# A change to a kernel

A Trainium2 kernel in Tile. Each change is traced through the code before it is run; then its result is given, and at the end why.

## The inputs

From the reference program:

~~~python
D_MODEL = 1024
BATCH = 1
SEQ = 512
DEPTH = 2
N_HEADS = 16
HEAD_DIM = D_MODEL // N_HEADS
N_MIXERS = 2
GRID_W = 64
NA_ROWS = 8
NA_COLS = 16
DIL_GROUPS = ((128, 1), (512, 4), (2048, 16))
N_GROUPS = len(DIL_GROUPS)
BAND_BLOCK = 128
D_FF = -(-8 * D_MODEL // (3 * 256)) * 256
RMS_EPS = 1e-6
NEG_INF = -1e30
N_A_LAYERS = (DEPTH + 1) // 2
N_B_LAYERS = DEPTH // 2
kernel_name = "hybrid_natten_dilated_encoder"
_drawn_inputs = setup_inputs
def setup_inputs(seed: int = 0) -> dict:
    key = jax.random.key(seed)
    ks = jax.random.split(key, 14)
    d = D_MODEL
    def w(k, shape, fan_in):
        return jax.random.normal(k, shape, jnp.float32) * fan_in ** -0.5
    def gain(k):
        return 1.0 + 0.02 * jax.random.normal(k, (DEPTH, d), jnp.float32)
    return {
        "x": jax.random.normal(ks[0], (BATCH, SEQ, d), jnp.float32),
        "norm_mix_pre": gain(ks[1]),
        "norm_mix_post": gain(ks[2]),
        "norm_ffn_pre": gain(ks[3]),
        "norm_ffn_post": gain(ks[4]),
        "na_w_qkv": w(ks[5], (N_A_LAYERS, d, 3 * d), d),
        "na_w_o": w(ks[6], (N_A_LAYERS, d, d), d),
        "na_rpb": 0.5 * jax.random.normal(ks[7], (N_A_LAYERS, N_HEADS, 2 * NA_ROWS - 1, 2 * NA_COLS - 1), jnp.float32),
        "dil_w_qkv": w(ks[8], (N_B_LAYERS, d, N_GROUPS * 3 * d), d),
        "dil_w_o": w(ks[9], (N_B_LAYERS, d, d), d),
        "ffn_w_gate": w(ks[10], (DEPTH, d, D_FF), d),
        "ffn_w_up": w(ks[11], (DEPTH, d, D_FF), d),
        "ffn_w_down": w(ks[12], (DEPTH, D_FF, d), D_FF),
    }
def setup_inputs(seed=0):
    import zlib
    import numpy as np
    out = dict(_drawn_inputs(seed))
    spreads = {}
    factors = {'norm_ffn_post': 3.418}
    for name, (base, spread) in spreads.items():
        noise = np.random.default_rng([zlib.crc32(name.encode()), seed]).standard_normal(out[name].shape)
        drawn = base * np.exp(spread * noise) if base else spread * noise
        out[name] = __import__('jax').numpy.asarray(drawn.astype(out[name].dtype))
    for name, factor in factors.items():
        out[name] = (out[name] * factor).astype(out[name].dtype)
    return out
~~~

## The kernel

This version passes the check below.

~~~python
from contextlib import ExitStack
import numpy as np
import concourse.bass as bass
import concourse.tile as tile
from concourse import mybir
from concourse._compat import with_exitstack
from concourse.masks import make_identity
F32 = mybir.dt.float32
F32R = mybir.dt.float32r
AF = mybir.ActivationFunctionType
ALU = mybir.AluOpType
P = 128
SEQ = 512
D = 1024
KD = D // P
NT = SEQ // P
HEADS = 16
HD = 64
PAIRS = HEADS // 2
FT = 22
COLS = 64
ROWS = 8
EPS = 1e-6
NEG = -1e30
BIG = 3.0e38
SLOPES = [float(np.float32(2.0) ** np.float32(-8.0 * (h + 1) / HEADS)) for h in range(HEADS)]
@with_exitstack
def encoder_kernel(ctx: ExitStack, tc: tile.TileContext, a: dict, out: bass.AP):
    nc = tc.nc
    act, dve, pool, pe = nc.scalar, nc.vector, nc.gpsimd, nc.tensor
    cpool = ctx.enter_context(tc.tile_pool(name="cpool", bufs=1))
    wpool = ctx.enter_context(tc.tile_pool(name="wpool", bufs=5))
    spool = ctx.enter_context(tc.tile_pool(name="spool", bufs=1))
    psum = ctx.enter_context(tc.tile_pool(name="psum", bufs=8, space=bass.MemoryType.PSUM))
    dpool = ctx.enter_context(tc.tile_pool(name="dpool", bufs=1, space=bass.MemoryType.DRAM))
    ident = cpool.tile([P, P], F32, name="ident")
    make_identity(nc, ident)
    mhalf = cpool.tile([P, 1], F32, name="mhalf")
    dve.memset(mhalf, -0.5)
    xh = cpool.tile([P, KD, 64 + SEQ], F32R, name="xh")
    xl = cpool.tile([P, KD, 64 + SEQ], F32R, name="xl")
    spill = [dpool.tile([NT, P, D], F32, name=f"spill{i}") for i in range(3)]
    def bank(name):
        return psum.tile([P, 512], F32, tag="b", name=name)
    def big(ep, name):
        return ep.tile([P, D], F32, tag="big", name=name, bufs=4)
    def small(name, n=1):
        return spool.tile([P, n], F32, tag=f"small{n}", name=name, bufs=16)
    def unit(src, name):
        raw = wpool.tile([P, D], F32, tag="raw", name=f"r_{name}", bufs=3)
        nc.sync.dma_start(raw, src)
        h = wpool.tile([P, D], F32R, tag="wh", name=f"h_{name}")
        l = wpool.tile([P, D], F32R, tag="wl", name=f"l_{name}")
        act.activation(h, raw, AF.Copy)
        dve.tensor_sub(l, raw, h.bitcast(F32))
        return h, l
    def mm3(o, s, m, start, stop):
        pe.matmul(o, s[0], m[1], start=start, stop=False, skip_group_check=True)
        pe.matmul(o, s[1], m[0], start=False, stop=False, skip_group_check=True)
        pe.matmul(o, s[0], m[0], start=False, stop=stop, skip_group_check=True)
    def both(hl, *ix):
        return hl[0][ix], hl[1][ix]
    X = (xh, xl)
    ALL = slice(None)
    def proj_T(o, u, t0, t1, first=64):
        for k in range(KD):
            mm3(o[:, t0:t1], both(u, ALL, slice(k * P, (k + 1) * P)),
                both(X, ALL, k, slice(first + t0, first + t1)), k == 0, k == KD - 1)
    def gain(ep, row, name):
        g = ep.tile([P, D], F32, tag="gain", name=name, bufs=2)
        nc.gpsimd.dma_start(g, bass.AP(tensor=row.tensor, offset=row.offset, ap=[[0, P], [1, D]]))
        return g
    def rstd_of(m0, m1, name):
        v = small(f"v_{name}")
        if m1 is None:
            dve.tensor_scalar(v, m0, EPS, None, op0=ALU.add)
        else:
            dve.tensor_scalar(v, m0, m1, EPS, op0=ALU.add, op1=ALU.add)
        r = small(f"rs_{name}")
        pool.tensor_tensor(r, v, mhalf, op=ALU.pow)
        return r
    def prenorm(ep, x, g, t, name, wrap=False):
        h = big(ep, f"hn_{name}")
        m = small(f"m_{name}")
        act.activation(h, x, AF.Square, scale=1.0 / 32.0, accum_out=m)
        r = rstd_of(m, None, name)
        dve.scalar_tensor_tensor(h, x, r, g, op0=ALU.mult, op1=ALU.mult)
        for hf in range(2):
            p = bank(f"tr_{name}_{hf}")
            for k in range(4):
                pe.transpose(p[:, k * P:(k + 1) * P], h[:, (4 * hf + k) * P:(4 * hf + k + 1) * P], ident)
            p3 = p.rearrange("p (k t) -> p k t", k=4)
            dst = (ALL, slice(4 * hf, 4 * hf + 4), slice(64 + t * P, 64 + (t + 1) * P))
            act.activation(xh[dst], p3, AF.Copy)
            dve.tensor_sub(xl[dst], p3, xh[dst].bitcast(F32))
            if wrap:
                ks = slice(4 * hf, 4 * hf + 4)
                act.activation(xh[:, ks, 0:64], xh[:, ks, SEQ:].bitcast(F32), AF.Copy)
                pool.tensor_copy(xl[:, ks, 0:64], xl[:, ks, SEQ:].bitcast(F32))
    def postnorm(ep, y, g, x, name):
        sq = big(ep, f"ysq_{name}")
        m0, m1 = small(f"ym0_{name}"), small(f"ym1_{name}")
        act.activation(sq[:, :512], y[0], AF.Square, scale=1.0 / 32.0, accum_out=m0)
        act.activation(sq[:, 512:], y[1], AF.Square, scale=1.0 / 32.0, accum_out=m1)
        r = rstd_of(m0, m1, "y" + name)
        for hf in range(2):
            s = slice(hf * 512, hf * 512 + 512)
            dve.scalar_tensor_tensor(sq[:, s], y[hf], r, g[:, s], op0=ALU.mult, op1=ALU.mult)
        dve.tensor_add(x, x, sq)
    def v_quarter(units, name, apool):
        u = [unit(units[kk], f"{name}{kk}") for kk in range(2)]
        vt = apool.tile([P, NT, 256], F32, tag="v", name=f"v_{name}", bufs=4)
        for t2 in range(2):
            p = bank(f"vp_{name}_{t2}")
            for tt in range(2):
                t = 2 * t2 + tt
                for k in range(KD):
                    mm3(p[:, tt * 256:(tt + 1) * 256], both(X, ALL, k, slice(64 + t * P, 64 + (t + 1) * P)),
                        both(u[k // 4], ALL, slice((k % 4) * 256, (k % 4 + 1) * 256)),
                        k == 0, k == KD - 1)
            act.activation(vt[:, 2 * t2:2 * t2 + 2, :], p.rearrange("p (t c) -> p t c", t=2), AF.Copy)
        return vt
    def proj_unit(src, name, first=64):
        u = unit(src, name)
        p = bank(f"pp_{name}")
        proj_T(p, u, 0, SEQ, first)
        return p
    def split_q(apool, p, name):
        q = apool.tile([P, 2, SEQ], F32R, tag="qk", name=f"qs_{name}", bufs=6)
        act.activation(q[0:64, 0], p[0:64], AF.Copy, scale=0.125)
        act.activation(q[64:128, 1], p[64:128], AF.Copy, scale=0.125)
        dve.scalar_tensor_tensor(q[64:128, 0], p[0:64], 0.125, q[0:64, 0].bitcast(F32),
                                 op0=ALU.mult, op1=ALU.subtract)
        dve.scalar_tensor_tensor(q[0:64, 1], p[64:128], 0.125, q[64:128, 1].bitcast(F32),
                                 op0=ALU.mult, op1=ALU.subtract)
        return q
    def split_k(apool, p, name):
        k = apool.tile([P, 2, SEQ], F32R, tag="qk", name=f"kd_{name}", bufs=6)
        kl = apool.tile([P, SEQ], F32R, tag="kl", name=f"kl_{name}", bufs=2)
        act.activation(k[0:64, 0], p[0:64], AF.Copy)
        act.activation(k[64:128, 1], p[64:128], AF.Copy)
        dve.tensor_copy(k[64:128, 0], p[0:64])
        dve.tensor_copy(k[0:64, 1], p[64:128])
        dve.tensor_sub(kl[0:64], p[0:64], k[0:64, 0].bitcast(F32))
        dve.tensor_sub(kl[64:128], p[64:128], k[64:128, 1].bitcast(F32))
        return k, kl
    def score3(o, q, kd, kl, hd, qs, ks):
        r = slice(64 * hd, 64 * hd + 64)
        pe.matmul(o, q[(ALL, hd) + qs], kd[(ALL, hd) + ks], start=True, stop=False)
        pe.matmul(o, q[(r, hd) + qs], kl[(r,) + ks], start=False, stop=True)
    def out_proj(ep, w, ots, layer, src):
        y = [bank(f"yo{layer}_{t}") for t in range(NT)]
        g1 = gain(ep, a["g_mix_post"][layer], f"gmq{layer}")
        g2 = gain(ep, a["g_ffn_pre"][layer], f"gfn{layer}")
        for kk in range(4):
            u = unit(w[0, kk], f"wo0{kk}_{layer}")
            for k2 in range(2):
                k = 2 * kk + k2
                for t in range(NT):
                    mm3(y[t], ots(k, t), both(u, ALL, slice(k2 * 512, k2 * 512 + 512)), k == 0, k == KD - 1)
        us = [unit(w[1, kk], f"wo1{kk}_{layer}") for kk in range(4)]
        for t in range(NT):
            y1 = bank(f"yo1_{t}_{layer}")
            for k in range(KD):
                mm3(y1, ots(k, t), both(us[k // 2], ALL, slice((k % 2) * 512, (k % 2) * 512 + 512)),
                    k == 0, k == KD - 1)
            x = big(ep, f"xo{layer}_{t}")
            nc.gpsimd.dma_start(x, src[t])
            postnorm(ep, (y[t], y1), g1, x, f"o{layer}_{t}")
            nc.gpsimd.dma_start(spill[2 * layer][t], x)
            prenorm(ep, x, g2, t, f"o{layer}_{t}")
    def ffn(ep, layer, apool):
        wg, wu, wd = a["wg"], a["wu"], a["wd"]
        hid = []
        def finish(f, pg, pu):
            s = ep.tile([P, 512], F32, tag="silu", name=f"s_{layer}_{f}", bufs=2)
            act.activation(s, pg, AF.Silu)
            dve.tensor_mul(s, s, pu)
            hh = apool.tile([P, 2, SEQ], F32R, tag="hid", name=f"hid_{layer}_{f}", bufs=FT)
            act.activation(hh[:, 0], s, AF.Copy)
            dve.tensor_sub(hh[:, 1], s, hh[:, 0].bitcast(F32))
            hid.append(hh)
        u, b = {}, {}
        for f in range(2):
            u[f, 0] = unit(wg[layer, f], f"g{layer}_{f}")
            u[f, 1] = unit(wu[layer, f], f"u{layer}_{f}")
            b[f, 0], b[f, 1] = bank(f"pg{layer}_{f}"), bank(f"pu{layer}_{f}")
        for hf in range(2):
            for f in range(2):
                for i in range(2):
                    proj_T(b[f, i], u[f, i], hf * 256, hf * 256 + 256)
        for f in range(2):
            finish(f, b[f, 0], b[f, 1])
        for f in range(2, FT):
            pg = proj_unit(wg[layer, f], f"g{layer}_{f}")
            pu = proj_unit(wu[layer, f], f"u{layer}_{f}")
            finish(f, pg, pu)
        y = [[bank(f"yd{layer}_{t}_{hf}") for hf in range(2)] for t in range(NT)]
        gp = gain(ep, a["g_ffn_post"][layer], f"gfp{layer}")
        if layer == 0:
            gn = gain(ep, a["g_mix_pre"][1], "gmp1")
        tail = 4
        def dmm(t, f, ud):
            for hf in range(2):
                mm3(y[t][hf], (hid[f][:, 0, t * P:(t + 1) * P], hid[f][:, 1, t * P:(t + 1) * P]),
                    both(ud, ALL, slice(hf * 512, hf * 512 + 512)), f == 0, f == FT - 1)
        for f in range(FT - tail):
            ud = unit(wd[layer, f], f"d{layer}_{f}")
            for t in range(NT):
                dmm(t, f, ud)
        uds = [unit(wd[layer, f], f"d{layer}_{f}") for f in range(FT - tail, FT)]
        for t in range(NT):
            for f in range(FT - tail, FT):
                dmm(t, f, uds[f - FT + tail])
            x = big(ep, f"xd{layer}_{t}")
            nc.gpsimd.dma_start(x, spill[2 * layer][t])
            postnorm(ep, y[t], gp, x, f"d{layer}_{t}")
            if layer == 1:
                nc.sync.dma_start(out[t], x)
            else:
                nc.gpsimd.dma_start(spill[1][t], x)
                prenorm(ep, x, gn, t, f"n{layer}_{t}")
    with tc.tile_pool(name="ep0", bufs=1) as ep:
        g0 = gain(ep, a["g_mix_pre"][0], "gmp0")
        for t in range(NT):
            x0 = big(ep, f"x0_{t}")
            nc.sync.dma_start(x0, a["x_cols"][t])
            prenorm(ep, x0, g0, t, f"a{t}", wrap=t == NT - 1)
    ropool = tc.tile_pool(name="rp0", bufs=1, side="right")
    rp = ropool.__enter__()
    rv = rp.tile([P, KD, 2, SEQ], F32R, name="ot0")
    with ExitStack() as l0:
        ap0 = l0.enter_context(tc.tile_pool(name="ap0", bufs=1))
        vq = [v_quarter(a["na_v"][qd], f"n{qd}", ap0) for qd in range(4)]
        pts = []
        for i in range(3):
            pt = ap0.tile([P, 1024], F32, name=f"pt0_{i}")
            dve.memset(pt[:, 448:576], 0.0)
            pts.append(pt)
        n_pt = 0
        for j in range(PAIRS):
            q = split_q(ap0, proj_unit(a["na_qk"][j], f"nq{j}", 0), f"n{j}")
            kd, kl = split_k(ap0, proj_unit(a["na_qk"][8 + j], f"nk{j}"), f"n{j}")
            o = bank(f"o0_{j}")
            for hd in range(2):
                h = 2 * j + hd
                bt = ap0.tile([P, 384], F32, tag="bias", name=f"b0_{h}", bufs=3)
                nc.gpsimd.dma_start(bt, a["na_bias"][h])
                pt = pts[n_pt % 3]
                n_pt += 1
                pr = [ap0.tile([P, 512], F32, tag="p", name=f"p0_{h}_{i}", bufs=4) for i in range(2)]
                mn = small(f"mn0_{h}", 4)
                sm = small(f"sm0_{h}", 4)
                rc = small(f"rc0_{h}", 4)
                sb = [bank(f"s0_{h}_{i}") for i in range(2)]
                kw = kd[:, hd].rearrange("p (b t) -> p b t", b=4)[:, 0:4:3, :]
                kwl = kl[64 * hd:64 * hd + 64].rearrange("p (b t) -> p b t", b=4)[:, 0:4:3, :]
                pe.matmul(sb[0][:, 0:256], q[:, hd, 0:P], kw, start=True, stop=False)
                pe.matmul(sb[0][:, 0:256], q[64 * hd:64 * hd + 64, hd, 0:P], kwl, start=False, stop=True)
                for i in range(3):
                    dst = sb[(i + 1) // 2][:, ((i + 1) % 2) * 256:((i + 1) % 2) * 256 + 256]
                    score3(dst, q, kd, kl, hd, (slice(P + P * i, 2 * P + P * i),), (slice(P * i, P * i + 256),))
                for e in range(2):
                    r = slice(64 * e, 64 * e + 64)
                    dve.tensor_tensor_reduce(pr[0][r, 0:128], sb[0][r, 128 - 128 * e:256 - 128 * e], bt[r, 256:384],
                                             -1.0, BIG, ALU.add, ALU.min, mn[r, 0:1])
                views = [pr[0][:, 0:128], pr[0][:, 128:384], pr[1][:, 0:256], pr[1][:, 256:512]]
                for i in range(3):
                    src = sb[(i + 1) // 2][:, ((i + 1) % 2) * 256:((i + 1) % 2) * 256 + 256]
                    dve.tensor_tensor_reduce(views[i + 1], src, bt[:, 0:256], -1.0, BIG, ALU.add, ALU.min,
                                             mn[:, i + 1:i + 2])
                for i in range(4):
                    act.activation(views[i], views[i], AF.Exp, bias=mn[:, i:i + 1], scale=-1.0,
                                   accum_out=sm[:, i:i + 1])
                dve.reciprocal(rc, sm)
                for i in range(4):
                    pool.tensor_scalar(views[i], views[i], rc[:, i:i + 1], 1.0, op0=ALU.mult, op1=ALU.mult)
                ta, tb = bank(f"ta0_{h}"), bank(f"tb0_{h}")
                eT = views[0]
                pe.transpose(ta[:, 0:128], views[1][:, 128:256], ident)
                pe.transpose(ta[:, 128:256], views[2][:, 0:128], ident)
                pe.transpose(ta[:, 320:448], views[1][:, 0:128], ident)
                pe.transpose(ta[:, 256:320], eT[64:128, :], ident[64:128, 64:128])
                pe.transpose(tb[:, 0:128], views[3][:, 128:256], ident)
                pe.transpose(tb[:, 128:192], eT[0:64, :], ident[0:64, 0:64])
                pe.transpose(tb[:, 192:320], views[2][:, 128:256], ident)
                pe.transpose(tb[:, 320:448], views[3][:, 0:128], ident)
                act.activation(pt[:, 0:448], ta[:, 0:448], AF.Copy)
                dve.tensor_copy(pt[:, 576:1024], tb[:, 0:448])
                ro = slice(64 * hd, 64 * hd + 64)
                vv = vq[j // 2]
                c = (h % 4) * 64
                for n, (kt, q0, p0) in enumerate(((0, 0, 256), (3, 256, 512), (1, 64, 0), (2, 192, 768))):
                    pe.matmul(o[ro, q0:q0 + 256], vv[:, kt, c:c + 64], pt[:, p0:p0 + 256],
                              start=n == 0, stop=n == 3, skip_group_check=True)
            o4 = o.rearrange("p (m r i) -> p m r i", r=4, i=ROWS)
            rh, rl = (rv[:, j, i].rearrange("p (r m i) -> p m r i", r=4, i=ROWS) for i in range(2))
            act.activation(rh, o4, AF.Copy)
            dve.tensor_sub(rl, o4, rh.bitcast(F32))
    epool = tc.tile_pool(name="ep1", bufs=1)
    ep = epool.__enter__()
    def ots(k, t):
        return tuple(rv[:, k, i, t * P:(t + 1) * P] for i in range(2))
    out_proj(ep, a["na_o"], ots, 0, a["x_cls"])
    ropool.__exit__(None, None, None)
    with tc.tile_pool(name="fp0", bufs=1, side="right") as fp:
        ffn(ep, 0, fp)
    epool.__exit__(None, None, None)
    ropool = tc.tile_pool(name="rp1", bufs=1, side="right")
    rp = ropool.__enter__()
    rv1 = rp.tile([P, KD, 2, SEQ], F32R, name="ot1")
    with ExitStack() as l1:
        ap1 = l1.enter_context(tc.tile_pool(name="ap1", bufs=1))
        dist = ap1.tile([P, 1152], F32, name="dist")
        nc.gpsimd.dma_start(dist, a["dist"])
        for qd in range(4):
            vg = [v_quarter(a["dil_v"][g, qd], f"d{g}_{qd}", ap1) for g in range(3)]
            for j in (2 * qd, 2 * qd + 1):
                q0 = split_q(ap1, proj_unit(a["dil_qk"][0, 0, j], f"dq0_{j}"), f"d{j}")
                kd, kl = split_k(ap1, proj_unit(a["dil_qk"][0, 1, j], f"dk0_{j}"), f"d{j}")
                qf, kf = [], []
                for g in (1, 2):
                    t_ = ap1.tile([P, 2, SEQ], F32, tag="qk", name=f"qk{g}_{j}", bufs=6)
                    act.activation(t_[:, 0], proj_unit(a["dil_qk"][g, 0, j], f"dq{g}_{j}"), AF.Copy, scale=0.125)
                    dve.tensor_copy(t_[:, 1], proj_unit(a["dil_qk"][g, 1, j], f"dk{g}_{j}"))
                    qf.append(t_[:, 0])
                    kf.append(t_[:, 1])
                o = bank(f"o1_{j}")
                bts = []
                for hd in range(2):
                    bt = ap1.tile([P, 1152], F32, tag="bias1", name=f"b1_{2 * j + hd}", bufs=2)
                    pool.tensor_scalar(bt, dist, SLOPES[2 * j + hd], 1.0, op0=ALU.mult, op1=ALU.mult)
                    bts.append(bt)
                for hf in range(2):
                    for hd in range(2):
                        h = 2 * j + hd
                        bt = bts[hd]
                        rw = slice(64 * hd, 64 * hd + 64)
                        pt = ap1.tile([P, 6, 2, P], F32, tag="pt", name=f"pt1_{h}_{hf}", bufs=3)
                        for c2 in range(2):
                            c = 2 * hf + c2
                            cs = slice(c * P, (c + 1) * P)
                            nm = f"{h}_{c}"
                            s1, s2 = bank(f"s1_{nm}"), bank(f"s2_{nm}")
                            score3(s1, q0, kd, kl, hd, (cs,), (ALL,))
                            for g in range(2):
                                pe.matmul(s2[:, g * P:(g + 1) * P], qf[g][rw, cs], kf[g][rw, cs],
                                          start=True, stop=True)
                            x = ap1.tile([P, 768], F32, tag="p", name=f"p1_{nm}", bufs=3)
                            ma, mb, sm, rc = (small(f"{n}_{nm}") for n in ("ma", "mb", "sm", "rc"))
                            dve.tensor_tensor_reduce(x[:, :512], s1, bt[:, (3 - c) * P:(7 - c) * P], -1.0, BIG,
                                                     ALU.add, ALU.min, ma)
                            dve.tensor_tensor_reduce(x[:, 512:], s2[:, :256], bt[:, 896:], -1.0, ma,
                                                     ALU.add, ALU.min, mb)
                            act.activation(x, x, AF.Exp, bias=mb, scale=-1.0, accum_out=sm)
                            dve.reciprocal(rc, sm)
                            pool.tensor_scalar(x, x, rc, 1.0, op0=ALU.mult, op1=ALU.mult)
                            ta, tb = bank(f"ta1_{nm}"), bank(f"tb1_{nm}")
                            for k in range(4):
                                pe.transpose(ta[:, k * P:(k + 1) * P], x[:, k * P:(k + 1) * P], ident)
                            for k in range(2):
                                pe.transpose(tb[:, k * P:(k + 1) * P], x[:, (4 + k) * P:(5 + k) * P], ident)
                            act.activation(pt[:, 0:4, c2, :], ta.rearrange("p (k t) -> p k t", k=4), AF.Copy)
                            dve.tensor_copy(pt[:, 4:6, c2, :], tb[:, :256].rearrange("p (k t) -> p k t", k=2))
                        c0 = (h % 4) * 64
                        for k in range(4):
                            pe.matmul(o[rw, hf * 256:hf * 256 + 256], vg[0][:, k, c0:c0 + 64], pt[:, k],
                                      start=hf == 0 and k == 0, stop=False, skip_group_check=True)
                        for c2 in range(2):
                            c = 2 * hf + c2
                            for g in (1, 2):
                                pe.matmul(o[rw, c * P:(c + 1) * P], vg[g][:, c, c0:c0 + 64], pt[:, 3 + g, c2],
                                          start=False, stop=hf == 1 and c2 == 1 and g == 2, skip_group_check=True)
                act.activation(rv1[:, j, 0], o, AF.Copy)
                dve.tensor_sub(rv1[:, j, 1], o, rv1[:, j, 0].bitcast(F32))
    epool = tc.tile_pool(name="ep2", bufs=1)
    ep = epool.__enter__()
    def ots1(k, t):
        return tuple(rv1[:, k, i, t * P:(t + 1) * P] for i in range(2))
    out_proj(ep, a["dil_o"], ots1, 1, spill[1])
    ropool.__exit__(None, None, None)
    with tc.tile_pool(name="fp1", bufs=1, side="right") as fp:
        ffn(ep, 1, fp)
    epool.__exit__(None, None, None)
def _blocks(w, cols):
    n = w.shape[1] // cols
    return w.reshape(KD, P, n, cols).transpose(2, 1, 0, 3).reshape(n, P, KD * cols)
def _v_units(w):
    return w.reshape(2, 4, P, 4, 256).transpose(3, 0, 2, 1, 4).reshape(4, 2, P, D)
def _o_units(w):
    return w.reshape(4, 2, P, 2, 512).transpose(3, 0, 2, 1, 4).reshape(2, 4, P, D)
def _na_bias(rpb):
    pad = np.concatenate([rpb, np.full((HEADS, 15, 1), NEG, rpb.dtype)], axis=2)
    cq, i = np.divmod(np.arange(P), ROWS)
    cc, r = np.divmod(np.arange(256), ROWS)
    ri = r[None] - i[:, None] + 7
    rel = cc[None] - cq[:, None]
    inner = pad[:, ri, np.where((rel >= 0) & (rel < 16), rel + 7, 31)]
    cc, r = np.divmod(np.arange(P), ROWS)
    ri = r[None] - i[:, None] + 7
    edge = pad[:, ri, cc[None] - (cq % 8)[:, None] + np.where(cq < 8, 7, 15)[:, None]]
    return np.concatenate([inner, edge], axis=2)
def _dist():
    m, i = np.divmod(np.arange(P), ROWS)
    d = 64 * (i[:, None] - i[None]) + 4 * (m[:, None] - m[None])
    blocks = []
    for e in range(7):
        s = np.abs(d + 3 - e)
        blocks.append(np.where(s <= 64, -s, NEG))
    s = np.abs(d)
    blocks.append(np.where(s <= 256, -s, NEG))
    blocks.append(np.where(s % 16 == 0, -s, NEG))
    return np.concatenate(blocks, axis=1).astype(np.float32)
def kernel(x, norm_mix_pre, norm_mix_post, norm_ffn_pre, norm_ffn_post, na_w_qkv, na_w_o, na_rpb,
           dil_w_qkv, dil_w_o, ffn_w_gate, ffn_w_up, ffn_w_down):
    import concourse.bacc as bacc
    from concourse.bass_utils import run_bass_kernel_spmd
    x = np.asarray(x)[0]
    na_w, dil_w = np.asarray(na_w_qkv)[0], np.asarray(dil_w_qkv)[0]
    dq = dil_w.reshape(D, 3, 3, D)
    arrays = {
        "x_cols": x.reshape(ROWS, COLS, D).transpose(1, 0, 2).reshape(NT, P, D),
        "x_cls": x.reshape(ROWS, 16, 4, D).transpose(2, 1, 0, 3).reshape(NT, P, D),
        "g_mix_pre": norm_mix_pre,
        "g_mix_post": norm_mix_post,
        "g_ffn_pre": norm_ffn_pre,
        "g_ffn_post": norm_ffn_post,
        "na_qk": _blocks(na_w[:, :2 * D], P),
        "na_v": _v_units(na_w[:, 2 * D:]),
        "na_o": _o_units(np.asarray(na_w_o)[0]),
        "na_bias": _na_bias(np.asarray(na_rpb)[0]),
        "dil_qk": np.stack([np.stack([_blocks(dq[:, g, i], P) for i in range(2)]) for g in range(3)]),
        "dil_v": np.stack([_v_units(dq[:, g, 2]) for g in range(3)]),
        "dil_o": _o_units(np.asarray(dil_w_o)[0]),
        "dist": _dist(),
        "wg": np.stack([_blocks(w, P) for w in np.asarray(ffn_w_gate)]),
        "wu": np.stack([_blocks(w, P) for w in np.asarray(ffn_w_up)]),
        "wd": np.asarray(ffn_w_down).reshape(2, FT, P, D),
    }
    arrays = {n: np.ascontiguousarray(v) for n, v in arrays.items()}
    nc = bacc.Bacc("TRN2", target_bir_lowering=False, num_devices=1)
    aps = {n: nc.dram_tensor(n, v.shape, mybir.dt.from_np(v.dtype), kind="ExternalInput").ap()
           for n, v in arrays.items()}
    out = nc.dram_tensor("out", (NT, P, D), F32, kind="ExternalOutput").ap()
    with tile.TileContext(nc) as tc:
        encoder_kernel(tc, aps, out)
    r = run_bass_kernel_spmd(nc, [arrays], core_ids=[0])
    y = r.results[0]["out"]
    return np.ascontiguousarray(y.reshape(4, 16, ROWS, D).transpose(2, 1, 0, 3).reshape(1, SEQ, D))
~~~

## The check

Each version is built for the chip and then run in the instruction-level simulator with its race detector on. The run must end, and the outputs must be finite and agree with the reference within bounds. A version can fail by a data race, a semaphore race, a deadlock, NaN or inf, wrong values, a read of memory that it has not written, or a refusal by the build. The simulator fills memory that was never written with NaN and refuses most reads of bytes that still belong to an earlier tile. Tile gives a tile its slot at its first write; tiles of one tag take their slots in the order in which the code first writes them, while other ready work may be reordered; a deadlock over slots is found when the kernel is built.

## Change 1, to the kernel above

~~~diff
--- before.py
+++ after.py
@@ -23,6 +23,7 @@
 EPS = 1e-6
 NEG = -1e30
 BIG = 3.0e38
+BANKS = {"pp": 2, "s": 3, "t": 2, "o": 1}
 SLOPES = [float(np.float32(2.0) ** np.float32(-8.0 * (h + 1) / HEADS)) for h in range(HEADS)]
 @with_exitstack
 def encoder_kernel(ctx: ExitStack, tc: tile.TileContext, a: dict, out: bass.AP):
@@ -30,8 +31,8 @@
     act, dve, pool, pe = nc.scalar, nc.vector, nc.gpsimd, nc.tensor
     cpool = ctx.enter_context(tc.tile_pool(name="cpool", bufs=1))
     wpool = ctx.enter_context(tc.tile_pool(name="wpool", bufs=5))
+    psum = ctx.enter_context(tc.tile_pool(name="psum", bufs=1, space=bass.MemoryType.PSUM))
     spool = ctx.enter_context(tc.tile_pool(name="spool", bufs=1))
-    psum = ctx.enter_context(tc.tile_pool(name="psum", bufs=8, space=bass.MemoryType.PSUM))
     dpool = ctx.enter_context(tc.tile_pool(name="dpool", bufs=1, space=bass.MemoryType.DRAM))
     ident = cpool.tile([P, P], F32, name="ident")
     make_identity(nc, ident)
@@ -40,17 +41,17 @@
     xh = cpool.tile([P, KD, 64 + SEQ], F32R, name="xh")
     xl = cpool.tile([P, KD, 64 + SEQ], F32R, name="xl")
     spill = [dpool.tile([NT, P, D], F32, name=f"spill{i}") for i in range(3)]
-    def bank(name):
-        return psum.tile([P, 512], F32, tag="b", name=name)
+    def bank(use, name):
+        return psum.tile([P, 512], F32, tag=use, name=name, bufs=BANKS[use])
     def big(ep, name):
         return ep.tile([P, D], F32, tag="big", name=name, bufs=4)
     def small(name, n=1):
         return spool.tile([P, n], F32, tag=f"small{n}", name=name, bufs=16)
-    def unit(src, name):
+    def unit(src, name, hl=wpool):
         raw = wpool.tile([P, D], F32, tag="raw", name=f"r_{name}", bufs=3)
         nc.sync.dma_start(raw, src)
-        h = wpool.tile([P, D], F32R, tag="wh", name=f"h_{name}")
-        l = wpool.tile([P, D], F32R, tag="wl", name=f"l_{name}")
+        h = hl.tile([P, D], F32R, tag="wh", name=f"h_{name}")
+        l = hl.tile([P, D], F32R, tag="wl", name=f"l_{name}")
         act.activation(h, raw, AF.Copy)
         dve.tensor_sub(l, raw, h.bitcast(F32))
         return h, l
@@ -86,7 +87,7 @@
         r = rstd_of(m, None, name)
         dve.scalar_tensor_tensor(h, x, r, g, op0=ALU.mult, op1=ALU.mult)
         for hf in range(2):
-            p = bank(f"tr_{name}_{hf}")
+            p = bank("t", f"tr_{name}_{hf}")
             for k in range(4):
                 pe.transpose(p[:, k * P:(k + 1) * P], h[:, (4 * hf + k) * P:(4 * hf + k + 1) * P], ident)
             p3 = p.rearrange("p (k t) -> p k t", k=4)
@@ -111,7 +112,7 @@
         u = [unit(units[kk], f"{name}{kk}") for kk in range(2)]
         vt = apool.tile([P, NT, 256], F32, tag="v", name=f"v_{name}", bufs=4)
         for t2 in range(2):
-            p = bank(f"vp_{name}_{t2}")
+            p = bank("pp", f"vp_{name}_{t2}")
             for tt in range(2):
                 t = 2 * t2 + tt
                 for k in range(KD):
@@ -120,9 +121,9 @@
                         k == 0, k == KD - 1)
             act.activation(vt[:, 2 * t2:2 * t2 + 2, :], p.rearrange("p (t c) -> p t c", t=2), AF.Copy)
         return vt
-    def proj_unit(src, name, first=64):
+    def proj_unit(src, name, first=64, use="pp"):
         u = unit(src, name)
-        p = bank(f"pp_{name}")
+        p = bank(use, f"pp_{name}")
         proj_T(p, u, 0, SEQ, first)
         return p
     def split_q(apool, p, name):
@@ -149,26 +150,20 @@
         pe.matmul(o, q[(ALL, hd) + qs], kd[(ALL, hd) + ks], start=True, stop=False)
         pe.matmul(o, q[(r, hd) + qs], kl[(r,) + ks], start=False, stop=True)
     def out_proj(ep, w, ots, layer, src):
-        y = [bank(f"yo{layer}_{t}") for t in range(NT)]
         g1 = gain(ep, a["g_mix_post"][layer], f"gmq{layer}")
         g2 = gain(ep, a["g_ffn_pre"][layer], f"gfn{layer}")
-        for kk in range(4):
-            u = unit(w[0, kk], f"wo0{kk}_{layer}")
-            for k2 in range(2):
-                k = 2 * kk + k2
-                for t in range(NT):
-                    mm3(y[t], ots(k, t), both(u, ALL, slice(k2 * 512, k2 * 512 + 512)), k == 0, k == KD - 1)
-        us = [unit(w[1, kk], f"wo1{kk}_{layer}") for kk in range(4)]
-        for t in range(NT):
-            y1 = bank(f"yo1_{t}_{layer}")
-            for k in range(KD):
-                mm3(y1, ots(k, t), both(us[k // 2], ALL, slice((k % 2) * 512, (k % 2) * 512 + 512)),
-                    k == 0, k == KD - 1)
-            x = big(ep, f"xo{layer}_{t}")
-            nc.gpsimd.dma_start(x, src[t])
-            postnorm(ep, (y[t], y1), g1, x, f"o{layer}_{t}")
-            nc.gpsimd.dma_start(spill[2 * layer][t], x)
-            prenorm(ep, x, g2, t, f"o{layer}_{t}")
+        with tc.tile_pool(name=f"op{layer}", bufs=3) as op:
+            us = [unit(w[k], f"wo{k}_{layer}", op if k > 4 else wpool) for k in range(KD)]
+            for t in range(NT):
+                y = [bank(("pp", "s")[t % 2], f"yo{layer}_{t}_{hf}") for hf in range(2)]
+                for k in range(KD):
+                    for hf in range(2):
+                        mm3(y[hf], ots(k, t), both(us[k], ALL, slice(hf * 512, hf * 512 + 512)), k == 0, k == KD - 1)
+                x = big(ep, f"xo{layer}_{t}")
+                nc.gpsimd.dma_start(x, src[t])
+                postnorm(ep, y, g1, x, f"o{layer}_{t}")
+                nc.gpsimd.dma_start(spill[2 * layer][t], x)
+                prenorm(ep, x, g2, t, f"o{layer}_{t}")
     def ffn(ep, layer, apool):
         wg, wu, wd = a["wg"], a["wu"], a["wd"]
         hid = []
@@ -184,7 +179,7 @@
         for f in range(2):
             u[f, 0] = unit(wg[layer, f], f"g{layer}_{f}")
             u[f, 1] = unit(wu[layer, f], f"u{layer}_{f}")
-            b[f, 0], b[f, 1] = bank(f"pg{layer}_{f}"), bank(f"pu{layer}_{f}")
+            b[f, 0], b[f, 1] = bank("pp", f"pg{layer}_{f}"), bank("s", f"pu{layer}_{f}")
         for hf in range(2):
             for f in range(2):
                 for i in range(2):
@@ -193,9 +188,10 @@
             finish(f, b[f, 0], b[f, 1])
         for f in range(2, FT):
             pg = proj_unit(wg[layer, f], f"g{layer}_{f}")
-            pu = proj_unit(wu[layer, f], f"u{layer}_{f}")
+            pu = proj_unit(wu[layer, f], f"u{layer}_{f}", use="s")
             finish(f, pg, pu)
-        y = [[bank(f"yd{layer}_{t}_{hf}") for hf in range(2)] for t in range(NT)]
+        use = ("t", "t", "pp", "pp", "s", "s", "s", "o")
+        y = [[bank(use[2 * t + hf], f"yd{layer}_{t}_{hf}") for hf in range(2)] for t in range(NT)]
         gp = gain(ep, a["g_ffn_post"][layer], f"gfp{layer}")
         if layer == 0:
             gn = gain(ep, a["g_mix_pre"][1], "gmp1")
@@ -241,7 +237,7 @@
         for j in range(PAIRS):
             q = split_q(ap0, proj_unit(a["na_qk"][j], f"nq{j}", 0), f"n{j}")
             kd, kl = split_k(ap0, proj_unit(a["na_qk"][8 + j], f"nk{j}"), f"n{j}")
-            o = bank(f"o0_{j}")
+            o = bank("o", f"o0_{j}")
             for hd in range(2):
                 h = 2 * j + hd
                 bt = ap0.tile([P, 384], F32, tag="bias", name=f"b0_{h}", bufs=3)
@@ -252,7 +248,7 @@
                 mn = small(f"mn0_{h}", 4)
                 sm = small(f"sm0_{h}", 4)
                 rc = small(f"rc0_{h}", 4)
-                sb = [bank(f"s0_{h}_{i}") for i in range(2)]
+                sb = [bank("s", f"s0_{h}_{i}") for i in range(2)]
                 kw = kd[:, hd].rearrange("p (b t) -> p b t", b=4)[:, 0:4:3, :]
                 kwl = kl[64 * hd:64 * hd + 64].rearrange("p (b t) -> p b t", b=4)[:, 0:4:3, :]
                 pe.matmul(sb[0][:, 0:256], q[:, hd, 0:P], kw, start=True, stop=False)
@@ -275,7 +271,7 @@
                 dve.reciprocal(rc, sm)
                 for i in range(4):
                     pool.tensor_scalar(views[i], views[i], rc[:, i:i + 1], 1.0, op0=ALU.mult, op1=ALU.mult)
-                ta, tb = bank(f"ta0_{h}"), bank(f"tb0_{h}")
+                ta, tb = bank("t", f"ta0_{h}"), bank("t", f"tb0_{h}")
                 eT = views[0]
                 pe.transpose(ta[:, 0:128], views[1][:, 128:256], ident)
                 pe.transpose(ta[:, 128:256], views[2][:, 0:128], ident)
@@ -325,7 +321,7 @@
                     dve.tensor_copy(t_[:, 1], proj_unit(a["dil_qk"][g, 1, j], f"dk{g}_{j}"))
                     qf.append(t_[:, 0])
                     kf.append(t_[:, 1])
-                o = bank(f"o1_{j}")
+                o = bank("o", f"o1_{j}")
                 bts = []
                 for hd in range(2):
                     bt = ap1.tile([P, 1152], F32, tag="bias1", name=f"b1_{2 * j + hd}", bufs=2)
@@ -341,7 +337,7 @@
                             c = 2 * hf + c2
                             cs = slice(c * P, (c + 1) * P)
                             nm = f"{h}_{c}"
-                            s1, s2 = bank(f"s1_{nm}"), bank(f"s2_{nm}")
+                            s1, s2 = bank("s", f"s1_{nm}"), bank("s", f"s2_{nm}")
                             score3(s1, q0, kd, kl, hd, (cs,), (ALL,))
                             for g in range(2):
                                 pe.matmul(s2[:, g * P:(g + 1) * P], qf[g][rw, cs], kf[g][rw, cs],
@@ -355,7 +351,7 @@
                             act.activation(x, x, AF.Exp, bias=mb, scale=-1.0, accum_out=sm)
                             dve.reciprocal(rc, sm)
                             pool.tensor_scalar(x, x, rc, 1.0, op0=ALU.mult, op1=ALU.mult)
-                            ta, tb = bank(f"ta1_{nm}"), bank(f"tb1_{nm}")
+                            ta, tb = bank("t", f"ta1_{nm}"), bank("t", f"tb1_{nm}")
                             for k in range(4):
                                 pe.transpose(ta[:, k * P:(k + 1) * P], x[:, k * P:(k + 1) * P], ident)
                             for k in range(2):
@@ -387,8 +383,6 @@
     return w.reshape(KD, P, n, cols).transpose(2, 1, 0, 3).reshape(n, P, KD * cols)
 def _v_units(w):
     return w.reshape(2, 4, P, 4, 256).transpose(3, 0, 2, 1, 4).reshape(4, 2, P, D)
-def _o_units(w):
-    return w.reshape(4, 2, P, 2, 512).transpose(3, 0, 2, 1, 4).reshape(2, 4, P, D)
 def _na_bias(rpb):
     pad = np.concatenate([rpb, np.full((HEADS, 15, 1), NEG, rpb.dtype)], axis=2)
     cq, i = np.divmod(np.arange(P), ROWS)
@@ -427,11 +421,11 @@
         "g_ffn_post": norm_ffn_post,
         "na_qk": _blocks(na_w[:, :2 * D], P),
         "na_v": _v_units(na_w[:, 2 * D:]),
-        "na_o": _o_units(np.asarray(na_w_o)[0]),
+        "na_o": np.asarray(na_w_o)[0].reshape(KD, P, D),
         "na_bias": _na_bias(np.asarray(na_rpb)[0]),
         "dil_qk": np.stack([np.stack([_blocks(dq[:, g, i], P) for i in range(2)]) for g in range(3)]),
         "dil_v": np.stack([_v_units(dq[:, g, 2]) for g in range(3)]),
-        "dil_o": _o_units(np.asarray(dil_w_o)[0]),
+        "dil_o": np.asarray(dil_w_o)[0].reshape(KD, P, D),
         "dist": _dist(),
         "wg": np.stack([_blocks(w, P) for w in np.asarray(ffn_w_gate)]),
         "wu": np.stack([_blocks(w, P) for w in np.asarray(ffn_w_up)]),
@@ -442,7 +436,7 @@
     aps = {n: nc.dram_tensor(n, v.shape, mybir.dt.from_np(v.dtype), kind="ExternalInput").ap()
            for n, v in arrays.items()}
     out = nc.dram_tensor("out", (NT, P, D), F32, kind="ExternalOutput").ap()
-    with tile.TileContext(nc) as tc:
+    with tile.TileContext(nc, schedule_with_timeline_sim=True) as tc:
         encoder_kernel(tc, aps, out)
     r = run_bass_kernel_spmd(nc, [arrays], core_ids=[0])
     y = r.results[0]["out"]
~~~

### Trace

1. Diff, in order.
- `BANKS` is new: pp 2, s 3, t 2, o 1.
- `psum` is opened before `spool`, with `bufs=1`.
- `bank(use, name)` selects a tag and its own `bufs`.
- `unit` gains `hl`, the pool for `wh`/`wl`.
- `prenorm` transposes use t; `v_quarter` uses pp; `proj_unit` uses pp unless told otherwise.
- `out_proj` is rewritten: eight [P, 1024] units, pool `op{layer}` with bufs 3, two banks per t, alternating pp and s.
- `ffn`: gate on pp, up on s; the eight `yd` banks spread over all tags.
- Attention, both layers: o on o, scores on s, transposes on t.
- Host: `_o_units` is removed; `na_o` and `dil_o` become (8, 128, 1024).
- `TileContext` gets `schedule_with_timeline_sim=True`.

2. PSUM space. Each tile is [P, 512] fp32 = 2048 B, one bank. 2+3+2+1 = 8 banks, and the Trainium skill's PSUM page gives 8 per partition. No `bank(` call keeps the one-argument form: prenorm, v_quarter, proj_unit, out_proj, ffn, and both attention loops all pass a use. The sum fits exactly.

3. Does moving `psum` ahead of `spool` matter? `small` names `spool` and `bank` names `psum` only when called, after both exist. One is SBUF and the other PSUM, so neither address space shifts the other. `hl=wpool` is evaluated at the def, and `wpool` is assigned above it.

4. Are the output weights still the right rows? The old form held w[half, kk][p, k2*512+c] = W[(2kk+k2)*128+p, half*512+c]. The new `w[k]` holds W[k*128+p, 0:1024], sliced `hf*512`. `rv[:, k]` has partition 64*hd+d for heads 2k and 2k+1, which is row 128k+p. For k=0, k=4 and k=7 the rows start at 0, 512 and 896. Both factors agree. `reshape(KD, P, D)` needs 1024*1024 elements and gets them. Nothing calls `_o_units` any more.

5. Unit slots in `out_proj`. k=0..4 take `wpool`, five slots each of wh and wl; k=5,6,7 take `op`, three each. All eight remain live until t=3 finishes, and the t loop makes no unit. Raw has three slots: raw 3 waits only for the activation and the subtraction of raw 0, which need h0 and l0, whose earlier holders are attention projections that end without this phase. The next wpool request, `g{layer}_0`, waits for us[0] to be last read at t=3; those matmuls need no ffn tile. No cycle appears.

6. SBUF in `out_proj`. cpool: 512 + 18432*2 + about 32 = 37408. wpool: 12288 + 20480*2 = 53248. spool about 1024. rv 32768. ep: big 16384, gain 8192, silu 4096 = 28672. op: 6*4096 = 24576. Total 177696, against about 212992. `op` closes before `fp` opens on the right, so the tight ffn sum (91680 + 28672 + 90112 = 210464) gains nothing. Could `ep` growing its `big` tag while `op` is open be trouble? `spool`'s `small4` first appears while `ap0` is open, in the same fashion, but that is not proof; the total leaves about 34 KiB even with the silu space counted. Bytes reused by `fp` after `op` and `rv` are ordered by Tile's pool releases.

7. Accumulation in `out_proj`. t=0: y = two pp banks; for each k the six matmuls alternate between y[0] and y[1] by `hf`. `start` is True on the first product at k=0, `stop` on the last at k=7. Since each hf has a private bank, the has_written clear of one cannot reach the other. t=1 takes two s banks, t=2 the pp pair again after `postnorm` of t=0 has read them, t=3 two s, one of them the third slot. `postnorm` indexes y[0], y[1], valid for a list. Each matmul is 512 columns, one bank.

8. Does out_proj block itself? At t=2, pp waits on Square and scalar_tensor_tensor of t=0. Those need small slots and `big` slots: xo, ysq, hn for each t over four slots. xo of t=1 takes the fourth; ysq of t=1 waits for xo, ysq or hn of t=0. x of t=0 is last read by the prenorm multiply and the spill DMA, which depend only on earlier work. Transposes use t, with two banks free of y. The chain ends.

9. ffn opening. `b[0,0]`, `b[1,0]` use pp (2 of 2), `b[0,1]`, `b[1,1]` use s (2 of 3). Interleaving by hf writes columns 0:256 in one group and 256:512 in a later one; the second start clears bits of a finished group, data stays. Then f=2: pg on pp waits for `finish(0)`, whose inputs pg0 and pu0 are complete. f=12 and f=21 behave alike: one pp and one s each, released by Silu and mul.

10. ffn down. y[0]=(t,t), y[1]=(pp,pp), y[2]=(s,s), y[3]=(s,o): counts 2,2,3,1 match `BANKS`. The danger is `prenorm` in layer 0, which needs t banks while the y are held. At t=0, `postnorm` reads y[0] first, which frees exactly both t banks; `tr_n0_0` then has a slot. y[1..3] hold other tags, and t=1..3 reuse t. Had y[3] held t, this would have been a cycle; the tuple places t first. Each bank holds one y tile with its own start.

11. Neighbourhood layer. Head 0: sb takes two of three s, head 1 takes the third and waits for one, released by `tensor_tensor_reduce`. ta and tb take both t banks, freed by the activation and tensor_copy into pt. pp: nq, nk consumed by the splits. o: one bank, o0_1 first written after o0_0 is read by `act.activation(rh, o4` and the subtraction; these require only PE work of pair 0. Pair 7 leads to `yo` on pp and s. v_quarter: two tiles per quarter on pp, each copied out.

12. Dilated layer. s1, s2 per (h, c): two of three; the next s1 takes the third, its s2 waits for the reductions of the earlier pair, which wait for nothing later. ta1, tb1 as above. o1_0 follows y[3][1] on tag o, read by layer 0's postnorm. The four projections of a pair cycle pp and each is read at once. In o, hd=1 uses other quadrants, so its start leaves rows 0:64 alone.

13. Could the changed scheduling reorder the shared-bank starts, for example na's n=1 (columns 256:512, `start=False`) before n=0? If so the bits would be wrong. Tile tracks PSUM by bank and gives two TensorE writes queue order in one tensor, which keeps n=0 first. How `schedule_with_timeline_sim` picks among ready work, and whether the builder accepts it, is not in the printed lines; it is taken as a choice of order within the same dependencies.

14. Weighing. Values, space and slot chains close. The riskiest new access is `tr_n0_*` on tag t while eight y banks are held, closed by `use = ("t", "t", "pp", "pp", "s", "s", "s", "o")` with postnorm before prenorm. The residue is the scheduler option, either refused or deadlocking over slots. The forecast is a pass.

Verdict before the run: it passes the check (chance of passing: 83 in 100).

### Result

The version passed the check.

## Why change 1 passed

A near version deadlocked:

~~~text
DeadlockException: Deadlock detected!
Tile tr_n0_0_0_4655 (needed by I-4656, InstMatmult from kernel.py::92) is waiting for a slot of tag 't' of pool 'psum' (bufs=2); all of that tag's slots are held by yd0_3_0_4038, yd0_3_1_4039.
Tile h_d2_01_5097 (needed by I-5099, InstActivation from kernel.py::55) is waiting for a slot of tag 'wh' of pool 'wpool' (bufs=5); all of that tag's slots are held by h_d0_00_4865, h_d0_01_4871, h_d1_00_4978, h_d1_01_4984, h_d2_00_5091.
Tile r_dq1_0_5278 (needed by I-5279, InstDMACopy from kernel.py::52) is waiting for a slot of tag 'raw' of pool 'wpool' (bufs=3); all of that tag's slots are held by r_d2_01_5095, r_dk0_0_5238, r_dq0_0_5202.
[cut]
~~~

From that version to this one:

~~~diff
--- before.py
+++ after.py
@@ -191,5 +191,5 @@
             pu = proj_unit(wu[layer, f], f"u{layer}_{f}", use="s")
             finish(f, pg, pu)
-        use = ("pp", "pp", "s", "s", "s", "o", "t", "t")
+        use = ("t", "t", "pp", "pp", "s", "s", "s", "o")
         y = [[bank(use[2 * t + hf], f"yd{layer}_{t}_{hf}") for hf in range(2)] for t in range(NT)]
         gp = gain(ep, a["g_ffn_post"][layer], f"gfp{layer}")
~~~

The easiest place to break is the FFN down projection of layer 0. Eight `yd` tiles fill all eight banks, and `prenorm` then asks for `bank("t", f"tr_{name}_{hf}")` after each t.

`use = ("t", "t", "pp", "pp", "s", "s", "s", "o")` gives both t banks to `y[0]`. `postnorm` reads `y[0]` before `prenorm` of t=0 needs a transpose bank, so a slot is free. Demand is 2, 2, 3 and 1, equal to `BANKS`.

The near version put "t", "t" last. Its message says `tr_n0_0_0_4655` waits for tag 't' while `yd0_3_0_4038` and `yd0_3_1_4039` hold both slots. Those are freed only by `postnorm` of t=3.

The return edge is not in the printed message. Likely it is tag "big" with `bufs=4`: the untransposed `hn` tiles of t=0, 1 and 2 keep three slots, the `xd` of t=3 takes the fourth, and its `ysq` finds none. The `wh` and `raw` waits listed after it concern the dilated units, likely downstream because their projections need the new `xh` and `xl`.

The deciding rule is slot reuse per tag: the message shows who holds the slots, and the code shows who frees them.

On a chip. No chip run of this version is shown, and a pass in the simulator leaves that open.

The trace in hindsight. The forecast was right. Step 10 decided it: it followed the t banks from `y[0]` to `tr_n0_0` and said a tuple with t at `y[3]` would be a cycle, which the near run confirms. It did not give the return edge, likely the four "big" slots.

False: step 12, "The four projections of a pair cycle pp". A pair makes six: q and k for group 0, then q and k for g = 1 and 2. Each is still read at once, so the conclusion stands.

Steps 13 and 14 guessed about `schedule_with_timeline_sim`. The result settles that the builder accepts the option and finds no deadlock here, and step 6's doubt about `ep` growing while `op` is open. The trace named no second fault.

To carry over. When one shared PSUM tag is split into tags with fixed counts and long-lived accumulators fill every bank, check that the tag needed by work between the accumulators' releases belongs to the accumulator released first, and count the other slots that the blocked work keeps.
